# Sigmoid branch gates of the last retention head: the later feature pairs go through the seven-product chain

A Trainium2 kernel in Tile, reviewed for correctness before it was run.

## The reference

~~~python
import jax, jax.numpy as jnp
from jax import lax
import numpy as np
D_MODEL = 1024
BATCH = 1
SEQ = 512
DEPTH = 1
N_META = 16
CHUNK = 128
PAD = CHUNK - N_META
RET_HEADS = 4
RET_DK = D_MODEL // RET_HEADS
RET_DV = 2 * RET_DK
SB_HEADS = D_MODEL // 64
SB_DH = 64
D_FF = -(-8 * D_MODEL // (3 * 256)) * 256
ROPE_BASE = 10000.0
NORM_EPS = 1e-6
GN_EPS = 1e-5
PROJ_SPLIT = (
    RET_HEADS * RET_DK,
    RET_HEADS * RET_DK,
    RET_HEADS * RET_DV,
    RET_HEADS * RET_DV,
    SB_HEADS * SB_DH,
    SB_HEADS * SB_DH,
    SB_HEADS * SB_DH,
    D_MODEL,
    D_MODEL,
)
PROJ_WIDTH = sum(PROJ_SPLIT)
kernel_name = "hybrid_retention_stickbreaking_block"
def rmsnorm(x, g):
    xf = x.astype(jnp.float32)
    y = xf * lax.rsqrt(jnp.mean(xf * xf, axis=-1, keepdims=True) + NORM_EPS)
    return (y * g.astype(jnp.float32)).astype(x.dtype)
def rotary(x, pos):
    half = x.shape[-1] // 2
    inv = ROPE_BASE ** (-jnp.arange(half, dtype=jnp.float32) / half)
    ang = pos[:, None] * inv[None, :]
    cos, sin = jnp.cos(ang), jnp.sin(ang)
    x1, x2 = x[..., :half], x[..., half:]
    return jnp.concatenate([x1 * cos - x2 * sin, x1 * sin + x2 * cos], axis=-1)
def retention_chunkwise(q, k, v):
    B, H, Lp, dk = q.shape
    dv = v.shape[-1]
    n = Lp // CHUNK
    log_g = jnp.log1p(-(2.0 ** (-5.0 - jnp.arange(H, dtype=jnp.float32))))
    idx = jnp.arange(CHUNK, dtype=jnp.float32)
    diff = idx[:, None] - idx[None, :]
    decay = jnp.where(diff >= 0, jnp.exp(log_g[:, None, None] * jnp.maximum(diff, 0.0)), 0.0)
    zeta = jnp.exp(log_g[:, None] * (CHUNK - 1.0 - idx))[:, :, None]
    xi = jnp.exp(log_g[:, None] * (idx + 1.0))[:, :, None]
    g_chunk = jnp.exp(log_g * CHUNK)[:, None, None]
    qc = q.reshape(B, H, n, CHUNK, dk)
    kc = k.reshape(B, H, n, CHUNK, dk)
    vc = v.reshape(B, H, n, CHUNK, dv)
    scores = jnp.einsum('bhncd,bhnsd->bhncs', qc, kc) * decay[:, None]
    inner = jnp.einsum('bhncs,bhnse->bhnce', scores, vc)
    def step(state, inp):
        q_i, k_i, v_i = inp
        cross = jnp.einsum('bhcd,bhde->bhce', q_i, state) * xi
        state = g_chunk * state + jnp.einsum('bhsd,bhse->bhde', k_i, v_i * zeta)
        return state, cross
    s0 = jnp.zeros((B, H, dk, dv), jnp.float32)
    _, cross = lax.scan(step, s0, (qc.transpose(2, 0, 1, 3, 4), kc.transpose(2, 0, 1, 3, 4), vc.transpose(2, 0, 1, 3, 4)))
    out = inner + cross.transpose(1, 2, 0, 3, 4)
    return out.reshape(B, H, Lp, dv)
def head_groupnorm(y):
    mu = jnp.mean(y, axis=-1, keepdims=True)
    var = jnp.mean(jnp.square(y - mu), axis=-1, keepdims=True)
    return (y - mu) * lax.rsqrt(var + GN_EPS)
def stick_breaking(q, k, v):
    Lp, d = q.shape[2], q.shape[3]
    scale = d ** -0.5
    outs = []
    for i in range(Lp // CHUNK):
        lk = (i + 1) * CHUNK
        q_blk = q[:, :, i * CHUNK:lk]
        k_pre, v_pre = k[:, :, :lk], v[:, :, :lk]
        z = jnp.einsum('bhtd,bhsd->bhts', q_blk, k_pre) * scale
        t_pos = i * CHUNK + jnp.arange(CHUNK)
        s_pos = jnp.arange(lk)
        valid = (s_pos[None, :] < t_pos[:, None]) & (s_pos[None, :] >= PAD)
        log_not = jnp.where(valid, jax.nn.log_sigmoid(-z), 0.0)
        after = lax.cumsum(log_not, axis=3, reverse=True) - log_not
        a = jnp.where(valid, jnp.exp(jax.nn.log_sigmoid(z) + after), 0.0)
        outs.append(jnp.einsum('bhts,bhse->bhte', a, v_pre))
    return jnp.concatenate(outs, axis=2)
def hybrid_mixer(hn, w_in, w_ret_out, w_sb_out, w_out):
    B, L, _ = hn.shape
    dtype = hn.dtype
    proj = hn @ w_in
    rq, rk, rv, rg, sq, sk, sv, ga, gb = jnp.split(proj, list(np.cumsum(PROJ_SPLIT)[:-1]), axis=-1)
    def heads(t, h):
        t = t.reshape(B, L, h, -1).transpose(0, 2, 1, 3).astype(jnp.float32)
        return jnp.pad(t, ((0, 0), (0, 0), (PAD, 0), (0, 0)))
    def merge_heads(t):
        t = t[:, :, PAD:]
        return t.transpose(0, 2, 1, 3).reshape(B, L, -1)
    pos = jnp.arange(L + PAD, dtype=jnp.float32) - PAD
    q_r = rotary(heads(rq, RET_HEADS), pos) * (RET_DK ** -0.5)
    k_r = rotary(heads(rk, RET_HEADS), pos)
    y_ret = head_groupnorm(retention_chunkwise(q_r, k_r, heads(rv, RET_HEADS)))
    y_ret = (jax.nn.silu(rg.astype(jnp.float32)) * merge_heads(y_ret)).astype(dtype) @ w_ret_out
    y_sb = merge_heads(stick_breaking(heads(sq, SB_HEADS), heads(sk, SB_HEADS), heads(sv, SB_HEADS)))
    y_sb = y_sb.astype(dtype) @ w_sb_out
    merged = jax.nn.sigmoid(ga) * y_ret + jax.nn.sigmoid(gb) * y_sb
    return merged @ w_out
def swiglu(hn, w_ffn_in, w_ffn_out):
    a, b = jnp.split(hn @ w_ffn_in, 2, axis=-1)
    return (jax.nn.silu(a) * b) @ w_ffn_out
def setup_inputs(seed: int = 0) -> dict:
    key = jax.random.key(seed)
    ks = jax.random.split(key, 12)
    f32 = jnp.float32
    nrm = lambda k, shape, fan: jax.random.normal(k, shape, f32) * (fan ** -0.5)
    gain = lambda k: 1.0 + 0.02 * jax.random.normal(k, (DEPTH, D_MODEL), f32)
    return {
        "x": jax.random.normal(ks[0], (BATCH, SEQ, D_MODEL), f32),
        "meta_tokens": jax.random.normal(ks[1], (N_META, D_MODEL), f32),
        "w_in": nrm(ks[2], (DEPTH, D_MODEL, PROJ_WIDTH), D_MODEL),
        "w_ret_out": nrm(ks[3], (DEPTH, RET_HEADS * RET_DV, D_MODEL), RET_HEADS * RET_DV),
        "w_sb_out": nrm(ks[4], (DEPTH, SB_HEADS * SB_DH, D_MODEL), SB_HEADS * SB_DH),
        "w_out": nrm(ks[5], (DEPTH, D_MODEL, D_MODEL), D_MODEL),
        "w_ffn_in": nrm(ks[6], (DEPTH, D_MODEL, 2 * D_FF), D_MODEL),
        "w_ffn_out": nrm(ks[7], (DEPTH, D_FF, D_MODEL), D_FF),
        "norm_mix_pre": gain(ks[8]),
        "norm_mix_post": gain(ks[9]),
        "norm_ffn_pre": gain(ks[10]),
        "norm_ffn_post": gain(ks[11]),
    }
def reference(x, meta_tokens, w_in, w_ret_out, w_sb_out, w_out, w_ffn_in, w_ffn_out,
              norm_mix_pre, norm_mix_post, norm_ffn_pre, norm_ffn_post):
    B = x.shape[0]
    meta = jnp.broadcast_to(meta_tokens.astype(x.dtype)[None], (B, N_META, x.shape[-1]))
    h = jnp.concatenate([meta, x], axis=1)
    for l in range(DEPTH):
        mix = hybrid_mixer(rmsnorm(h, norm_mix_pre[l]), w_in[l], w_ret_out[l], w_sb_out[l], w_out[l])
        h = h + rmsnorm(mix, norm_mix_post[l])
        ff = swiglu(rmsnorm(h, norm_ffn_pre[l]), w_ffn_in[l], w_ffn_out[l])
        h = h + rmsnorm(ff, norm_ffn_post[l])
    return h[:, N_META:]
_drawn_inputs = setup_inputs
def setup_inputs(seed=0):
    import zlib
    import numpy as np
    out = dict(_drawn_inputs(seed))
    spreads = {}
    factors = {'norm_mix_post': 3.466, 'norm_ffn_pre': 3.518, 'norm_ffn_post': 4.904}
    for name, (base, spread) in spreads.items():
        noise = np.random.default_rng([zlib.crc32(name.encode()), seed]).standard_normal(out[name].shape)
        drawn = base * np.exp(spread * noise) if base else spread * noise
        out[name] = __import__('jax').numpy.asarray(drawn.astype(out[name].dtype))
    for name, factor in factors.items():
        out[name] = (out[name] * factor).astype(out[name].dtype)
    return out
~~~

## The kernel before

This version passed the check below.

Parts that the change does not touch are left out, as marked.

~~~python
from contextlib import ExitStack
import numpy as np
import concourse.bass as bass
import concourse.tile as tile
from concourse import mybir
from concourse.masks import make_identity
from concourse._compat import with_exitstack
F32 = mybir.dt.float32
F32R = mybir.dt.float32r
AF = mybir.ActivationFunctionType
ALU = mybir.AluOpType
PSUM = bass.MemoryType.PSUM
P = 128
NM = 16
T = 512
L = NM + T
NT = T // P
D = 1024
KD = D // P
RH, DK, DV = 4, 256, 512
SH, DH = 16, 64
FF = 2816
NF = FF // P
O_RQ, O_RK, O_RV, O_RG = 0, 1024, 2048, 4096
O_SQ, O_SK, O_SV, O_GA, O_GB = 6144, 7168, 8192, 9216, 10240
LS = "left"
RS = "right"
# ... lines 28 to 46 left out
):
    nc = tc.nc
    x, out = x[0], out[0]
    w_in, w_ret_out, w_sb_out = w_in[0], w_ret_out[0], w_sb_out[0]
    w_out, w_ffn_in, w_ffn_out = w_out[0], w_ffn_in[0], w_ffn_out[0]
    ps_p = ctx.enter_context(tc.tile_pool(name="ps_p", bufs=2, space=PSUM))
    ps_b = ctx.enter_context(tc.tile_pool(name="ps_b", bufs=2, space=PSUM))
    ps_ac = ctx.enter_context(ExitStack())
    ps_a = ps_ac.enter_context(tc.tile_pool(name="ps_a", bufs=2, space=PSUM))
    third, turns_p = [], [0]
    def bank_p():
        turns_p[0] += 1
        pool = third[0] if third and turns_p[0] % 3 == 0 else ps_p
        return pool.tile([P, 512], F32, tag="p", name="pp")
    def bank_a():
        return ps_a.tile([P, 2, 512], F32, tag="a", name="pa")
    def bank_b():
        return ps_b.tile([P, 512], F32, tag="b", name="pb")
    cst = ctx.enter_context(tc.tile_pool(name="cst", bufs=1, side=LS, reuse_waits="tile"))
    wraw = ctx.enter_context(tc.tile_pool(name="wraw", bufs=4, side=LS, reuse_waits="tile"))
    wun = ctx.enter_context(tc.tile_pool(name="wun", bufs=5, side=LS, reuse_waits="tile"))
    ident = cst.tile([P, P], F32, name="ident")
    make_identity(nc, ident)
    nhalf = cst.tile([P, 1], F32, name="nhalf")
# ... lines 71 to 73 left out
    def keep(ins):
        return tc.keep_in_program_order(ins) if pinned[0] else ins
    def mm(*args, **kw):
        return keep(nc.tensor.matmul(*args, **kw))
# ... lines 78 to 88 left out
    def stand_behind(ins, prev):
        if prev is not None:
            order = mybir.DependencyInfo(mybir.DependencyClass.NoSync, mybir.DependencyReason.DATA)
            tc.add_manual_dep(ins.ins, prev.ins.name, order, reason="turns")
    def raw_of(src):
        raw = wraw.tile([P, src.shape[0] // P, src.shape[1]], F32, tag="raw", name="raw")
        nc.sync.dma_start(raw, src.rearrange("(k p) c -> p k c", p=P))
        return raw
    def load_units(src, kn, cn, views, wun=wun):
        raws = [raw_of(src[ks * P : (ks + kl) * P, cs : cs + cl]) for ks, kl, cs, cl in views]
        res = []
        for raw, (ks, kl, cs, cl) in zip(raws, views):
            wh = wun.tile([P, kl, cl], F32R, tag="wh", name="wh")
            wl = wun.tile([P, kl, cl], F32R, tag="wl", name="wl")
# ... lines 103 to 132 left out
    H, KH = T // 2, KD // 2
    class Tokens:
# ... lines 135 to 139 left out
        def room(self, pool):
            self.th = pool.tile([P, 4, KH, H], F32R, name="th", bufs=1)
            self.tl = pool.tile([P, 4, KH, H], F32R, name="tl", bufs=1)
            for n in range(4):
                self.sums[n + 1] = (self.th[:, n], self.tl[:, n])
        def row_steps(self, k, t, u):
# ... lines 146 to 156 left out
            nc.scalar.activation(self.th[:, :, k, :], t, AF.Copy)
            self.owed[k] = lambda: lo_of(self.tl[:, :, k, :], t, self.th[:, :, k, :])
        def operand(self, name):
            h, l = self.quarter(int(name[1]) - 1, int(name[2]) - 1) if name[0] == "b" else self.sums[int(name[1])]
            return (lambda k: h[:, k, :]), (lambda k: l[:, k, :])
    PRODUCTS = [("a11", "b11"), ("a12", "b21"), ("s2", "t2"), ("s3", "t3"), ("s1", "t1"), ("s4", "b22"), ("a22", "t4")]
    def wun_split(v):
        wh = wun.tile([P, v.shape[1], v.shape[2]], F32R, tag="wh", name="wh")
        wl = wun.tile([P, v.shape[1], v.shape[2]], F32R, tag="wl", name="wl")
        split(wh, wl, v)
        return wh, wl
    def feat_quarters(src, sums, pin=False):
# ... lines 169 to 171 left out
        x = sums.tile([P, KD, P], F32, tag="st", name="st")
        y = sums.tile([P, KD, P], F32, tag="st", name="st")
# ... lines 174 to 179 left out
        a, c, b, d = wun_split(raw1), wun_split(y), wun_split(x), wun_split(A22)
        cut = lambda u, k: (u[0][:, k, :], u[1][:, k, :])
        return dict(a11=cut(a, f), a12=cut(a, g), s2=cut(b, f), s3=cut(b, g), s1=cut(c, f), s4=cut(c, g), a22=d)
    def tok_quarters(src, sums=None):
# ... lines 184 to 187 left out
        u["a12"] = wun_split(A12)
        if sums is None:
            u["a22"] = wun_split(A22)
            nc.gpsimd.tensor_tensor(A22, A21, A22, op=ALU.add)
# ... lines 192 to 196 left out
        x = sums.tile([P, KH, 256], F32, tag="st", name="st")
        y = sums.tile([P, KH, 256], F32, tag="st", name="st")
# ... lines 199 to 203 left out
        return u
    def seven(product, bank1, bank2, ub, after=lambda n: None):
        n = ub.shape[-1]
        p1 = bank1()
# ... lines 208 to 225 left out
    def feat_seven(u, tok, ub):
        def product(n, dst):
            a, b = PRODUCTS[n]
            feat_mm(dst, u[a], *tok.operand(b), KH)
        one = iter([bank_p, bank_p, lambda: bank_a()[:, 0, :]])
        seven(product, lambda: next(one)()[:, :H], lambda: bank_b().rearrange("p (a b) -> p a b", a=2), ub)
    def tok_seven(u, tok, ub, done, after=lambda n: None):
        def product(name, dst, more=False, last=False):
            a, b = name
            xh, xl = tok.operand(b)
            for s in range(2):
                ts_ = slice(s * P, (s + 1) * P)
                tok_mm(dst[:, s * 256 : (s + 1) * 256], [u[a]], lambda k: xh(k)[:, ts_], lambda k: xl(k)[:, ts_], first=not more and s == 0, last=True, skip_group_check=True)
        def add(d, p):
            nc.vector.tensor_tensor(d, p, d, op=ALU.add)
# ... lines 241 to 262 left out
        done(1, 0, pa)
    def feat_chain(u, tok, q, beside):
        banks = {}
        def product(name, bank, more=False):
# ... lines 267 to 290 left out
    hn = hpool.enter_context(tc.tile_pool(name="hn", bufs=1, side=LS, reuse_waits="tile"))
    hT = hn.tile([P, KD, L], F32R, name="hT")
    hL = hn.tile([P, KD, L], F32R, name="hL")
    xm = hn.tile([P, KD, 48], F32R, name="xm")
# ... lines 295 to 306 left out
    NGE = 3
    spill = ctx.enter_context(tc.tile_pool(name="spill", bufs=1, space=bass.MemoryType.DRAM))
    mS_d = spill.tile([P, KD, T], F32, name="mS_d")
    gb_d = spill.tile([P, KD, T], F32, name="gb_d")
    ga_d = spill.tile([P, NGE, T], F32, name="ga_d")
    tpc = ExitStack()
    tpool = tpc.enter_context(tc.tile_pool(name="tpool", bufs=1, side=LS, reuse_waits="tile"))
    tokens = Tokens(hT, hL, NM)
    tokens.room(tpool)
    s2y = ExitStack()
    ypool = s2y.enter_context(tc.tile_pool(name="ypool", bufs=1, side=RS, reuse_waits="tile"))
    ysb = ypool.tile([P, KD, T], F32, name="ysb")
    class Work:
        def __init__(self):
            self.items, self.cur, self.units = [], None, {}
        def add(self, load, steps):
            self.items.append((load, steps))
        def step(self):
            while True:
                if self.cur is None:
                    if not self.items:
                        return 0
# ... lines 329 to 336 left out
                except StopIteration:
                    self.cur = None
        def drain(self):
            while self.step():
# ... lines 341 to 370 left out
    with tc.tile_pool(name="s2", bufs=2, side=RS, reuse_waits="tile") as s2:
        for t, n, b in (("vs", 256, 1), ("mg", P, 1), ("mx", P, 1), ("vt", NT * 4 * P, 2), ("go", T, 2), ("am", T, 1)):
            s2.tile([P, n], F32, tag=t, name=t, bufs=b)
        for j in range(NT):
            if j % 2:
                s2.tile([P, 2 * NM + (2 * j + 1) * P], F32, tag=f"sp{j // 2}", name="sp", bufs=2)
            for t in ("ah", "al"):
                s2.tile([P, T - j * P], F32, tag=f"{t}{j}", name=t, bufs=1 + (j > 1))
        mask = s2.tile([P, L], F32, name="mask", bufs=1)
        nc.gpsimd.memset(mask, 0.0)
        nc.gpsimd.tensor_copy(mask[:, T - P + NM :], ident)
        vms = [s2.tile([P, 4, P], F32R, name=f"vm{i}", bufs=1) for i in range(2)]
        for vm in vms:
            nc.gpsimd.memset(vm.bitcast(F32), 0.0)
        xmd = s2.tile([P, KD, 64], F32R, name="xmd", bufs=1)
        NS = 3
        sms = []
        for i in range(NS):
            t = s2.tile([P, L + 2], F32, name=f"sm{i}", bufs=1)
            nc.gpsimd.memset(t[:, L : L + 2], 0.0)
            sms.append(t)
        both = s2.tile([P, T], F32R, tag="am", name="am", bufs=1)
# ... lines 393 to 395 left out
        class Values:
            def __init__(self, c):
                self.c = c
            def load(self):
                c = self.c
                src = w_in[:, O_SV + 256 * c : O_SV + 256 * (c + 1)]
                self.vt = vts[c] = s2.tile([P, NT, 4, P], F32R, tag="vt", name="vt")
                self.units = load_units(src, KD, 256, [(0, 4, 0, 256), (4, 4, 0, 256)])
            def begin(self):
                c = self.c
                src = w_in[:, O_SV + 256 * c : O_SV + 256 * (c + 1)]
                self.vt = vts[c] = s2.tile([P, NT, 4, P], F32R, tag="vt", name="vt")
                self.raws = [raw_of(src[4 * P * i : 4 * P * (i + 1), :]) for i in range(2)]
                self.units = []
            def take(self, i):
                raw = self.raws[i]
                u = [wun.tile([P, 4, 256], F32R, tag=n, name=n) for n in ("wh", "wl")]
                self.units.append(u)
                tc.keep_in_program_order(nc.scalar.activation(u[0], raw, AF.Copy))
                return lambda: tc.keep_in_program_order(lo_of(u[1], raw, u[0]))
            def part(self, js):
                vt = self.vt
                for j in js:
                    ps = bank_p()[:, :256]
                    t0 = NM + j * P
                    yield from tok_steps(ps, self.units, lambda k: hT[:, k, t0 : t0 + P], lambda k: hL[:, k, t0 : t0 + P])
                    pv = ps.rearrange("p (h d) -> p h d", h=4)
                    split(vt[:, j, :, 0:DH], vt[:, j, :, DH:], pv)
            def tail(self, bank=bank_p):
# ... lines 425 to 432 left out
                vs = s2.tile([32, 256], F32, tag="vs", name="vs", bufs=1)
# ... lines 434 to 440 left out
            def first(self):
                return (self.load, lambda _: self.part((0, 1)))
            def second(self):
                def steps(_):
                    yield from self.part((2, 3))
                    yield from self.tail()
                return (lambda: None, steps)
        kl0 = s2.tile([P, 2, 264], F32R, name="kl0", bufs=1)
        nc.gpsimd.memset(kl0[64:128].bitcast(F32), 0.0)
        kl1s = [s2.tile([P, 2, 264], F32R, name=f"kl1{i}", bufs=1) for i in range(2)]
        for kl in kl1s:
            nc.gpsimd.memset(kl[0:64].bitcast(F32), 0.0)
        qks, key_copies = {}, []
        flat = lambda t: t.rearrange("p a b -> p (a b)")
        def qk_work(work, p, bank=bank_p, what="qk"):
            def q_load():
                return feat_units(w_in[:, O_SQ + P * p : O_SQ + P * (p + 1)])
            def q_steps(us):
                ps = bank()
                yield from feat_steps(ps, us[0], xtok, ltok)
                qa = s2.tile([P, T], F32R, tag="qa", name="qa")
                qb = s2.tile([P, T], F32R, tag="qb", name="qb")
# ... lines 463 to 467 left out
            def k_load():
                return feat_units(w_in[:, O_SK + P * p : O_SK + P * (p + 1)])
            def k_steps(us):
                ka = s2.tile([P, 2, 264], F32R, tag="ka", name="ka", bufs=1)
                kb = s2.tile([P, 2, 264], F32R, tag="kb", name="kb")
                kl1 = kl1s[p % 2]
                for i in range(2):
                    cs = slice(264 * i, 264 * (i + 1))
                    pk = bank()[:, :264]
                    yield from feat_steps(pk, us[0], lambda k: hT[:, k, cs], lambda k: hL[:, k, cs])
                    nc.scalar.activation(ka[0:64, i], pk[0:64], AF.Copy)
                    nc.scalar.activation(ka[64:128, i], pk[0:64], AF.Copy)
# ... lines 480 to 489 left out
        def gate_tile():
            if s3_pool:
                return s3_pool[0].tile([P, 2, T], F32, tag="gb", name="go", bufs=2)[:, 0]
            return s2.tile([P, T], F32, tag="go", name="go", bufs=2)
        def gate_work(work, off, f, dst):
            def load():
                return feat_units(w_in[:, off + P * f : off + P * (f + 1)])
            def steps(us):
                ps = bank_p()
                yield from feat_steps(ps, us[0], xtok, ltok)
                g = gate_tile()
                nc.scalar.activation(g, ps, AF.Sigmoid)
                nc.sync.dma_start(dst[:, f, :], g)
            work.add(load, steps)
        cnt, two_sp = [0], [None]
        def score(p, hd, i):
            qs, kd, kl = qks[p]
# ... lines 507 to 509 left out
            ts_ = slice(i * P, (i + 1) * P)
            w = 264 if n > 512 else n
            parts = [slice(c, c + w) for c in range(0, n, w)]
            zs = []
# ... lines 514 to 520 left out
            if i % 2:
                two_sp[0] = s2.tile([P, 2 * n - P], F32, tag=f"sp{i // 2}", name="sp", bufs=2)
            sp2 = two_sp[0]
            sp = sp2[:, n - P :] if i % 2 else sp2[:, :n]
            for z, cs in zip(zs, parts):
                nc.scalar.activation(sm[:, r0 + cs.start : r0 + cs.stop], z, AF.Sigmoid, scale=-0.125)
                nc.scalar.activation(sp[:, cs], z, AF.Sigmoid, scale=0.125)
            rev = sm[:, r0:L][:, ::-1]
            nc.vector.tensor_tensor_scan(rev, rev, mask[:, r0:][:, ::-1], 0.0, op0=ALU.mult, op1=ALU.max)
            nc.vector.tensor_tensor(sp, sp, sm[:, r0 + 1 : L + 1], op=ALU.mult)
            return sp, sp2
        def split_meta(att):
            g = s2.tile([P, NT, 32], F32R, tag="mg", name="mg", bufs=1)
            for i in range(0, NT, 2):
                two = slice(i, i + 2)
                m = att[i][1][:, : 2 * (NM + (i + 1) * P)].rearrange("p (a b) -> p a b", a=2)[:, :, 0:NM]
                nc.gpsimd.tensor_copy(g[:, two, 0:NM], m)
                nc.gpsimd.tensor_tensor(g[:, two, NM:], m, g[:, two, 0:NM].bitcast(F32), op=ALU.subtract)
            return g
        def turn_meta(hd, g):
            x = s2.tile([P, NT, 32], F32, tag="mx", name="x", bufs=1)
# ... lines 542 to 545 left out
        def turn(j, att):
# ... lines 547 to 550 left out
            ah = s2.tile([P, w], F32R, tag=f"ah{j}", name="ah", bufs=1 + (j > 1))
            al = s2.tile([P, w], F32R, tag=f"al{j}", name="al", bufs=1 + (j > 1))
            split(ah, al, pt[:, :w])
            return ah, al
        def values(p, hd, aT):
# ... lines 556 to 559 left out
            for n, j in enumerate((3, 2, 1, 0)):
                for t in range(2):
                    mm(y[:, j * P :], vt[:, j, hl, :], aT[j][t], start=False, stop=(n == NT - 1 and t == 1))
            a, b = (slice(0, 64), slice(64, 128)) if hd == 0 else (slice(64, 128), slice(0, 64))
            nc.scalar.activation(ysb[a, p, :], y[b], AF.Copy)
            nc.vector.tensor_tensor(ysb[a, p, :], y[a], ysb[a, p, :], op=ALU.add)
        NPAIR = SH // 2
# ... lines 567 to 579 left out
        def head(p, hd):
            q, g = (p, 1) if hd == 0 else (p + 1, 0)
            ahead = ((1.0, z, 3), (1.3, t, 3), (1.3, t, 2)) if hd == 0 else ((1.3, t, 3), (1.3, t, 2), (1.0, z, 3))
            seq = (*ahead, (1.3, z, 2), (0.2, t, 1), (0.8, z, 1), (1.2, tm, 0), (1.8, t, 0), (1.4, z, 0), (1.2, pv, 0))
            return [
                (w, lambda fn=fn, i=i: fn(q, g, i) if fn is z else fn(p, hd, i)) for w, fn, i in seq if fn is not z or q < NPAIR
            ]
        grow = s2.tile([KD, P], F32, tag="mg", name="grow", bufs=1)
        gcol = s2.tile([P, KD], F32, name="gcol", bufs=1)
# ... lines 589 to 591 left out
        def xload(i):
            if i == NT:
                nc.sync.dma_start(xts[i][:NM], meta)
            else:
                nc.sync.dma_start(xts[i], x[i * P : (i + 1) * P, :])
        def norm(i):
            n = NM if i == NT else P
            xt = xts[i]
            junk = bank_a().rearrange("p a b -> p (a b)")
            ss = rss[i] = cst.tile([P, 1], F32, name=f"ss{i}")
            if i == 0:
                so = cst.tile([P, 1], F32, name="so")
                jv = s2.tile([P, 512], F32, tag="qb", name="jv")
# ... lines 605 to 614 left out
        def innorm(i):
            n = NM if i == NT else P
            c0 = 0 if i == NT else NM + i * P
            xt, ss = xts[i], rss[i]
            for j in range(2):
                hx = s2.tile([P, 512], F32, tag="qb", name="hx")
# ... lines 621 to 627 left out
        def first_tile(v):
# ... lines 629 to 632 left out
            for j in range(2):
                hx = s2.tile([P, 512], F32, tag="qb", name="hx")
# ... lines 635 to 654 left out
        zeros = s2.tile([P, T], F32R, tag="qa", name="zeros")
# ... lines 656 to 675 left out
        def first_bank():
            kp.append(None)
            return bank_a()[:, 0, :] if len(kp) > 1 else bank_p()
        qk_work(work, 0, first_bank)
        for j in range(NT):
# ... lines 681 to 696 left out
        ps_x = ps_ac.enter_context(tc.tile_pool(name="ps_x", bufs=3, space=PSUM))
        third.append(ps_ac.enter_context(tc.tile_pool(name="ps_q", bufs=1, space=PSUM)))
        def bank_x():
            return ps_x.tile([P, 512], F32, tag="x", name="px")
        FILL = [["b1", "b2"], ["b3"], ["v", "b4"], ["v"], ["v", "b5"], ["v"], ["b6", "b7"], ["a0", "a1"]]
        LATE = ["a2"]
        def fill(work, p, es):
            cols = 0
            for e in es:
# ... lines 706 to 709 left out
                elif e == "v":
                    work.add(*halves[0].second())
                    cols += KD * (3 * 512 + 2 * 256)
                else:
                    off, dst = (O_GB, gb_d) if e[0] == "b" else (O_GA, ga_d)
                    gate_work(work, off, int(e[1]), dst)
                    cols += KD * 3 * T
            return cols
        halves = [None]
        work = Work()
        fill(work, 0, ["b0"])
        qk_work(work, 1, what="q")
        done = [0.0, 0]
        def run(pieces, cols):
            total = sum(w for w, _ in pieces)
            for w, fn in pieces:
                fn()
                done[0] += cols * w / total
                while done[1] < round(done[0]):
                    done[1] += work.step()
        run([(3.0, lambda: None)] + [(1.0, lambda i=i: z(0, 0, i)) for i in (3, 2, 1, 0)], 2 * KD * 3 * T)
        turns += [None, *key_copies[0:2]]
        for p in range(NPAIR):
            cols = 0
# ... lines 734 to 743 left out
    with tc.tile_pool(name="s3", bufs=1, side=RS, reuse_waits="tile") as s3:
        s3.tile([P, 2, T], F32, tag="gb", name="gb", bufs=2)
        def all_rows():
            for k in range(KH):
                t = s3.tile([P, 4, H], F32, tag="ts", name="ts", bufs=2)
                yield from tokens.row_steps(k, t, s3.tile([P, H], F32, tag="tu", name="tu", bufs=2))
        token_sums = all_rows()
        yh = s3.tile([P, KD, T], F32R, name="yh")
        yl = s3.tile([P, KD, T], F32R, name="yl")
# ... lines 753 to 760 left out
        ps_a = ps_ac.enter_context(tc.tile_pool(name="ps_a", bufs=2, space=PSUM))
        pinned[0] = False
        for f in range(0, KD, 2):
            if f:
                us = feat_units(w_sb_out[:, P * f : P * (f + 2)])
            gb = s3.tile([P, 2, T], F32, tag="gb", name="gb", bufs=2)
            nc.sync.dma_start(gb, gb_d[:, f : f + 2, :])
            for e in range(2):
                ps = bank_p()
                feat_mm(ps, us[e], lambda k: yh[:, k, :], lambda k: yl[:, k, :])
                nc.vector.tensor_tensor(gb[:, e, :], ps, gb[:, e, :], op=ALU.mult)
                for _ in range(6):
                    next(token_sums, None)
                if f + e in (2, 4, 6, 7):
                    tc.keep_in_program_order(tokens.owed.pop(min(tokens.owed))())
            nc.sync.dma_start(mS_d[:, f : f + 2, :], gb)
            split_in_order[0] = f == 0
    s2y.close()
    s4c = ExitStack()
    RT = 3
    s4 = s4c.enter_context(tc.tile_pool(name="s4", bufs=2, side=RS, reuse_waits="tile"))
    s4.tile([P, L], F32R, tag="qk", name="qk", bufs=8)
    cosT = s4.tile([P, L], F32, name="cosT", bufs=1)
    sinT = s4.tile([P, L], F32, name="sinT", bufs=1)
    nc.scalar.dma_start(cosT, rot[0])
    nc.scalar.dma_start(sinT, rot[1])
    xm2 = s4.tile([P, KH, 48], F32R, name="xm2", bufs=1)
    nc.vector.memset(xm2[:, :, 16:32].bitcast(F32), 0.0)
    rvm = s4.tile([80, DV], F32R, name="rvm", bufs=1)
    nc.vector.memset(rvm.bitcast(F32), 0.0)
    smt = s4.tile([80, T], F32R, name="smt", bufs=1)
    nc.vector.memset(smt.bitcast(F32), 0.0)
    for j in range(NT):
        for n in ("sh", "sl"):
            s4.tile([P, T - j * P], F32R, tag=f"{n}{j}", name=n, bufs=1)
    s4.tile([P, L], F32, tag="dec", name="dec", bufs=1)
    s4.tile([P, 3, 512], F32, tag="ub", name="ub", bufs=1)
    s4.tile([P, NT, DV], F32, tag="g", name="g", bufs=1)
    acc = s4.tile([P, KD, T], F32, name="acc", bufs=1)
    for n in ("vh", "vl"):
        s4.tile([P, NT, DV], F32R, tag=n, name=n, bufs=1)
    s4.tile([P, KH, 256], F32, tag="st", name="st")
    xd = s4.tile([P, L], F32, tag="rt", name="xd", bufs=RT)[:, : 2 * KH * NM].rearrange("p (a b c) -> p a b c", a=2, b=KH)
# ... lines 804 to 814 left out
    def rv_proj(h):
        u = tok_quarters(w_in[:, O_RV + DV * h : O_RV + DV * (h + 1)], s4 if h else None)
        ub = s4.tile([P, 3, 512], F32, tag="ub", name="ub", bufs=1)
        vs = s4.tile([P, L], F32, tag="rt", name="vs", bufs=RT)[:NM, :DV]
        def meta_part(n):
            c = 0 if n == 1 else 1
            ps, cs = bank_b()[:48, :256], slice(256 * c, 256 * (c + 1))
            ws = ((xm[:, 0:KH], u["a11"]), (xm[:, KH:KD], u["a12"])) if c == 0 else ((xm[:, 0:KH], u["s1"]), (xm2, u["a22"]))
            for i, (m, w) in enumerate(ws):
                for k in range(KH):
# ... lines 825 to 828 left out
        vh = s4.tile([P, NT, DV], F32R, tag="vh", name="vh", bufs=1)
        vl = s4.tile([P, NT, DV], F32R, tag="vl", name="vl", bufs=1)
        def done(c, t, v):
            dst = lambda o: o[:, 2 * t : 2 * t + 2, 256 * c : 256 * (c + 1)]
            split(dst(vh), dst(vl), v.rearrange("p (a b) -> p a b", a=2))
        tok_seven(u, tokens, ub, done, after=meta_part)
        split(rvm[0:16, :], rvm[64:80, :], vs)
        nc.scalar.activation(rvm[32:48, :], rvm[0:16, :].bitcast(F32), AF.Copy)
        return [(vh[:, j, :], vl[:, j, :]) for j in range(NT)]
    def rotate(x1, x2, c, s, shp, hl):
        def tmp():
            t = s4.tile([P, L], F32, tag="rt", name="rt", bufs=RT)
# ... lines 841 to 851 left out
    def qk_tile():
        return s4.tile([P, L], F32R, tag="qk", name="qk", bufs=8)
    def ret_qk(h):
        uq = feat_quarters(w_in[:, O_RQ + DK * h : O_RQ + DK * (h + 1)], s4)
        uk = feat_units(w_in[:, O_RK + DK * h : O_RK + DK * (h + 1)])
        pks = []
        def keys(e):
            pk = bank_a()
            pks.append(pk[:, :, :264])
            for i in range(2):
                cs = slice(264 * i, 264 * (i + 1))
                feat_mm(pk[:, i, :264], uk[e], lambda k: hT[:, k, cs], lambda k: hL[:, k, cs])
        pq = s4.tile([P, 3, 512], F32, tag="ub", name="ub", bufs=1)
        feat_chain(uq, tokens, pq, lambda: keys(0))
        q = [(qk_tile(), qk_tile()) for _ in range(2)]
        idf = lambda t: t[:, :T]
        rotate(pq[:, 0, :], pq[:, 1, :], cosT[:, NM:], sinT[:, NM:], idf, [(a[:, :T], b[:, :T]) for a, b in q])
        keys(1)
        k = [(qk_tile(), qk_tile()) for _ in range(2)]
        two = lambda t: t.rearrange("p (a b) -> p a b", a=2)
        rotate(pks[0], pks[1], two(cosT), two(sinT), two, [(two(a), two(b)) for a, b in k])
        return q, k
    def ret_scores(h, q, k):
        st = []
        dec = s4.tile([P, L], F32, tag="dec", name="dec", bufs=1)
# ... lines 877 to 883 left out
        tmm = s4.tile([P, T], F32, tag="rt", name="tm", bufs=RT)
        nc.vector.tensor_tensor(tmm[:NM], pb[:NM], dec[0:NM, NM:], op=ALU.mult)
        tms = {}
        for j in range(NT):
# ... lines 888 to 897 left out
            if j < 3:
                tm = s4.tile([P, T], F32, tag="rt", name="tm", bufs=RT)
# ... lines 900 to 903 left out
        for j in range(NT):
            w = T - j * P
            sh = s4.tile([P, w], F32R, tag=f"sh{j}", name="sh", bufs=1)
            sl = s4.tile([P, w], F32R, tag=f"sl{j}", name="sl", bufs=1)
# ... lines 908 to 910 left out
    def ret_pv(h, st, vts, us, gts):
        for i in range(NT):
            y = bank_b() if i else bank_a()[:, 0, :]
            mm(y, smt[:, i * P : (i + 1) * P], rvm, start=True, stop=False)
            for j in range(i + 1):
# ... lines 916 to 921 left out
            stt = s4.tile([P, 6], F32, tag="bn", name="bn")
            nc.vector.bn_stats(stt, y)
            mv = s4.tile([P, 2], F32, tag="mv", name="mv")
            nc.vector.bn_aggr(mv, stt)
            rs = s4.tile([P, 1], F32, tag="rs", name="rs")
            rstd_of(rs, mv[:, 1:2], 1e-5, 1.0)
            yn = s4.tile([P, DV], F32, tag="rt", name="yn", bufs=RT)
            nc.vector.tensor_scalar(yn, y, mv[:, 0:1], rs, op0=ALU.subtract, op1=ALU.mult)
            nc.vector.tensor_tensor(gts[i], yn, gts[i], op=ALU.mult)
    def ret_gate(u):
        ub = s4.tile([P, 3, 512], F32, tag="ub", name="ub", bufs=1)
        g = s4.tile([P, NT, DV], F32, tag="g", name="g", bufs=1)
        def done(c, t, v):
            dst = g[:, 2 * t : 2 * t + 2, 256 * c : 256 * (c + 1)]
            nc.scalar.activation(dst, v.rearrange("p (a b) -> p a b", a=2), AF.Silu)
        tok_seven(u, tokens, ub, done)
        return [g[:, i, :] for i in range(NT)]
    def ret_T(gts):
# ... lines 940 to 948 left out
    def ret_out(h, yT, done):
        for c in range(2):
            src = w_ret_out[DV * h : DV * (h + 1), 512 * c : 512 * (c + 1)]
            us = load_units(src, 4, 512, [(0, 4, 0, 256), (0, 4, 256, 256)])
            for f in range(4 * c, 4 * c + 4):
                wh, wl = us[(f % 4) // 2]
                fs = slice((f % 2) * P, (f % 2 + 1) * P)
                ps = bank_p()
                feat_mm(ps, (wh[:, :, fs], wl[:, :, fs]), lambda k: yT[k][0], lambda k: yT[k][1], 4)
                done(f, ps)
    def first(f, ps):
        nc.scalar.activation(acc[:, f, :], ps, AF.Copy)
    def add(f, ps):
        nc.vector.tensor_tensor(acc[:, f, :], ps, acc[:, f, :], op=ALU.add)
    vts = rv_proj(0)
    for h in range(RH):
        q, k = ret_qk(h)
        us = tok_quarters(w_in[:, O_RG + DV * h : O_RG + DV * (h + 1)], s4)
        st = ret_scores(h, q, k)
        gts = ret_gate(us)
        ret_pv(h, st, vts, us, gts)
        yT = ret_T(gts)
        if h + 1 < RH:
            vts = rv_proj(h + 1)
            ret_out(h, yT, first if h == 0 else add)
        else:
            gall = [s4.tile([P, 4, T], F32, tag=t, name="ga", bufs=1) for t in ("vh", "vl")]
            ga = [gall[f // 4][:, f % 4, :] for f in range(KD)]
            base = []
            for f in range(0, KD, 2):
                mb = s4.tile([P, 2, T], F32, tag="st", name="mb")
                nc.sync.dma_start(mb, mS_d[:, f : f + 2, :])
                base += [mb[:, 0, :], mb[:, 1, :]]
                def gate(f):
                    nc.vector.tensor_tensor(acc[:, f, :], acc[:, f, :], ga[f], op=ALU.mult)
                    nc.vector.tensor_tensor(acc[:, f, :], acc[:, f, :], base[f], op=ALU.add)
                for e in range(f, f + 2):
                    if e < NGE:
                        nc.sync.dma_start(ga[e], ga_d[:, e, :])
                    else:
                        (u,) = feat_units(w_in[:, O_GA + P * e : O_GA + P * (e + 1)])
                        ps = bank_p()
                        feat_mm(ps, u, xtok, ltok)
                        nc.scalar.activation(ga[e], ps, AF.Sigmoid)
                    gate(e)
            def merge(f, ps):
                t = s4.tile([P, L], F32, tag="rt", name="mg", bufs=RT)[:, :T]
                nc.vector.tensor_tensor(t, ps, ga[f], op=ALU.mult)
                nc.vector.tensor_tensor(t, t, acc[:, f, :], op=ALU.add)
                split(hT[:, f, NM:], hL[:, f, NM:], t)
            ret_out(h, yT, merge)
    s4c.close()
    tpc.close()
    s6 = ctx.enter_context(tc.tile_pool(name="s6", bufs=1, side=RS, reuse_waits="tile"))
    h2 = s6.tile([P, NT, D], F32, name="h2")
    s6c = ExitStack()
    sst = s6c.enter_context(tc.tile_pool(name="sst", bufs=2, side=RS, reuse_waits="tile"))
    n2 = s6c.enter_context(tc.tile_pool(name="n2", bufs=1, side=RS, reuse_waits="tile"))
    nT = n2.tile([P, KD, T], F32R, name="nT")
    nL = n2.tile([P, KD, T], F32R, name="nL")
    with tc.tile_pool(name="s6w", bufs=4, side=RS, reuse_waits="tile") as s6w, tc.tile_pool(
        name="s6t", bufs=2, side=RS, reuse_waits="tile"
    ) as s6t:
        gpost = s6t.tile([P, D], F32, name="gpost", bufs=1)
        gffn = s6t.tile([P, D], F32, name="gffn", bufs=1)
        us = [tok_units(w_out[:, 0:512]), tok_units(w_out[:, 512:1024], wun=s6w)]
        nc.sync.dma_start(gpost, g_mix_post.to_broadcast([P, D]))
        for i in range(NT):
            nc.sync.dma_start(h2[:, i, :], x[i * P : (i + 1) * P, :])
        nc.sync.dma_start(gffn, g_ffn_pre.to_broadcast([P, D]))
        def col(name):
            return s6t.tile([P, 1], F32, tag=name, name=name, bufs=4)
        st = {}
        def out_half(i, c):
            t0 = NM + i * P
            if c == 0:
                st[i] = (s6t.tile([P, D], F32, tag="mix", name="mix", bufs=4), [col("sc0"), col("sc1")])
            mix, sc = st[i]
            cs = slice(512 * c, 512 * (c + 1))
            ps = bank_b() if i < 2 and c == 0 else bank_p()
            tok_mm(ps, us[c], lambda k: hT[:, k, t0 : t0 + P], lambda k: hL[:, k, t0 : t0 + P])
            sq = s6t.tile([P, 512], F32, tag="sq", name="sq")
            nc.scalar.activation(sq, ps, AF.Square, scale=D**-0.5, accum_out=sc[c])
            nc.vector.tensor_tensor(mix[:, cs], ps, gpost[:, cs], op=ALU.mult)
        def norms(i):
# ... lines 1034 to 1037 left out
            for c in range(2):
                cs = slice(512 * c, 512 * (c + 1))
                nc.vector.scalar_tensor_tensor(h2[:, i, cs], mix[:, cs], rs, h2[:, i, cs], op0=ALU.mult, op1=ALU.add)
                sq = s6t.tile([P, 512], F32, tag="sq", name="sq")
# ... lines 1042 to 1055 left out
        def turn_sums(i):
            half = lambda i, j: st[i][0][:, 512 * j : 512 * (j + 1)]
            sub = lambda d, p, q: nc.vector.tensor_tensor(d, p, q, op=ALU.subtract)
            t1, t2, t3, t4 = half(i, 0), half(i + 2, 1), half(i + 2, 0), half(i, 1)
            sub(t1, t3, t1)
# ... lines 1061 to 1076 left out
        tn = ctx.enter_context(tc.tile_pool(name="tn", bufs=1, side=LS, reuse_waits="tile"))
# ... lines 1078 to 1084 left out
        def begin(f, b, cs):
            feat_mm(early[f][:, b, cs], ffn0[b][f], lambda k: nT[:, k, cs], lambda k: nL[:, k, cs])
        for cs in (slice(0, H), slice(H, T)):
            for f, b in begun:
                begin(f, b, cs)
    gp = ctx.enter_context(tc.tile_pool(name="gp", bufs=1, side=LS, reuse_waits="tile"))
    NPF, REST = NF // 2, 4
    gt = gp.tile([P, NPF, 4, H], F32, name="gt")
    gs = {}
    def gate_split(f):
        gs[f] = [gp.tile([P, T], F32R, tag=n, name=n, bufs=REST + 2) for n in ("gh", "gl")]
        split(*gs[f], gt[:, f // 2, 2 * (f % 2) : 2 * (f % 2) + 2, :].rearrange("p t n -> p (t n)"))
    with tc.tile_pool(name="s7", bufs=2, side=RS, reuse_waits="tile") as s7:
        for f2 in range(NPF):
            if f2 == 0:
                for e in range(2):
                    f = 2 * f2 + e
                    ps = early[f]
                    s = s7.tile([P, T], F32, tag="ub", name="s")
                    nc.scalar.activation(s, ps[:, 0, :], AF.Silu)
                    nc.vector.tensor_tensor(gt[:, f2, 2 * e : 2 * e + 2, :], *[v.rearrange("p (t n) -> p t n", t=2) for v in (ps[:, 1, :], s)], op=ALU.mult)
                continue
            ua, ub_ = [feat_quarters(w_ffn_in[:, o + 256 * f2 : o + 256 * (f2 + 1)], sst, f2 == 1) for o in (0, FF)]
            qa, qb = [s7.tile([P, 4, H], F32, tag="ub", name="ub") for _ in range(2)]
            feat_seven(ua, ntok, qa)
# ... lines 1110 to 1114 left out
    ps_c = ctx.enter_context(tc.tile_pool(name="ps_c", bufs=4, space=PSUM))
    def bank_c():
        return ps_c.tile([P, 512], F32, tag="c", name="pc")
    with tc.tile_pool(name="s8", bufs=2, side=RS, reuse_waits="tile") as s8:
        gfin = s8.tile([P, D], F32, name="gfin", bufs=1)
        nc.scalar.dma_start(gfin, g_ffn_post.to_broadcast([P, D]))
        banks = [(f(), f()) for f in (bank_p, bank_b, bank_c, bank_c)]
        def col(name):
            return s8.tile([P, 1], F32, tag=name, name=name, bufs=NT)
        def rows(f2):
            raws = [raw_of(w_ffn_out[f * P : (f + 1) * P, :]) for f in (2 * f2, 2 * f2 + 1)]
            res = []
            for e in range(2):
                gate_split(2 * f2 + e)
                wh = wun.tile([P, D], F32R, tag="wh", name="wh")
                wl = wun.tile([P, D], F32R, tag="wl", name="wl")
# ... lines 1131 to 1148 left out
        for i in range(NT):
            sc, fo = [col("sc0"), col("sc1")], s8.tile([P, D], F32, tag="fo", name="fo")
            for c in range(2):
# ... lines 1152 to 1154 left out
                sq = s8.tile([P, 512], F32, tag="sq", name="sq")
# ... lines 1156 to 1160 left out
                nc.vector.tensor_tensor(fo[:, cs], banks[i][c], gfin[:, cs], op=ALU.mult)
            for c0, c1, queue in ((0, 512, nc.sync), (512, D, nc.sync)) if i < NT - 1 else ((0, 512, nc.sync), (512, 768, nc.scalar), (768, D, nc.sync)):
                cs = slice(c0, c1)
                nc.vector.scalar_tensor_tensor(fo[:, cs], fo[:, cs], rs, h2[:, i, cs], op0=ALU.mult, op1=ALU.add)
                queue.dma_start(out[i * P : (i + 1) * P, cs], fo[:, cs])
_INS = [
    "x", "meta_tokens", "w_in", "w_ret_out", "w_sb_out", "w_out", "w_ffn_in", "w_ffn_out",
    "norm_mix_pre", "norm_mix_post", "norm_ffn_pre", "norm_ffn_post",
]
_OUTS = [((1, T, D), "float32")]
def _tables():
    half = DK // 2
    inv = 10000.0 ** (-np.arange(half, dtype=np.float64) / half)
    inv = inv.astype(np.float32)
    ang = (inv[:, None] * np.arange(L, dtype=np.float32)[None, :]).astype(np.float32).astype(np.float64)
    rot = np.stack([np.cos(ang), np.sin(ang)]).astype(np.float32)
    lg = np.log1p(-(2.0 ** (-5.0 - np.arange(RH, dtype=np.float64))))
    diff = np.arange(L)[None, :] - np.arange(P)[:, None]
    dec = np.where(diff >= 0, np.exp(lg[:, None, None] * np.maximum(diff, 0)[None]), 0.0) * DK**-0.5
    return rot, dec.astype(np.float32)
def kernel(**inputs):
# ... lines 1182 to 1189 left out
    for name, a in given:
        arrays[f"in_{name}_dram"] = a
        args.append(nc.dram_tensor(f"in_{name}_dram", a.shape, _mybir.dt.from_np(a.dtype), kind="ExternalInput").ap())
    for i, (shape, dtype) in enumerate(_OUTS):
        dt = _mybir.dt.from_np(np.dtype(dtype))
        args.append(nc.dram_tensor(f"out_{i}_dram", shape, dt, kind="ExternalOutput").ap())
# ... lines 1196 to 1200 left out
~~~

## The change

In the last retention head, gate features 4 to 7 were each projected by a full-width three-term matmul. The change computes them two features at a time with the seven-product scheme already used for the retention queries, reusing the token sums that are still resident, so the tensor engine does less work. The chain writes its four quarters straight into the gate tile, and one in-place sigmoid finishes both features. Features 0 to 2 still come from the spilled copy, and feature 3 keeps the direct projection.

~~~diff
--- before.py
+++ after.py
@@ -984,13 +984,17 @@
                     nc.vector.tensor_tensor(acc[:, f, :], acc[:, f, :], base[f], op=ALU.add)
                 for e in range(f, f + 2):
                     if e < NGE:
                         nc.sync.dma_start(ga[e], ga_d[:, e, :])
-                    else:
+                    elif f < 4:
                         (u,) = feat_units(w_in[:, O_GA + P * e : O_GA + P * (e + 1)])
                         ps = bank_p()
                         feat_mm(ps, u, xtok, ltok)
                         nc.scalar.activation(ga[e], ps, AF.Sigmoid)
+                    elif e == f:
+                        two = gall[f // 4][:, f % 4 : f % 4 + 2, :]
+                        feat_chain(feat_quarters(w_in[:, O_GA + P * f : O_GA + P * (f + 2)], s4), tokens, two, lambda: None)
+                        nc.scalar.activation(two, two, AF.Sigmoid)
                     gate(e)
             def merge(f, ps):
                 t = s4.tile([P, L], F32, tag="rt", name="mg", bufs=RT)[:, :T]
                 nc.vector.tensor_tensor(t, ps, ga[f], op=ALU.mult)
~~~

## The check

The check is the build for the chip, then a run in the instruction-level simulator with its race detector on. The run must end, and the outputs must be finite and agree with the reference within bounds. The ways it can end:

A. it passes
B. a data race: two accesses to the same memory (SBUF, PSUM or DRAM) that nothing orders, a PSUM bank conflict among them
C. a semaphore race: a wait that different increments can meet, or an increment or clear that is not ordered with a wait and can change what the wait sees
D. deadlock or hang: instructions wait on each other for ever, whether the build finds the cycle, the simulator stops, or the run times out
E. NaN or inf turns up in an output or on the way
F. wrong values: finite, but they differ from the reference by more than the check allows
G. a read of memory that was never written or still holds another tile's data, or an access out of bounds
H. the build refuses the kernel: no space, an operand or instruction that the hardware rules do not allow, or a check of the builder such as low-precision accumulation
I. the chip stops the program with an error

## The review, before the run

**Slots of tag `st` in pool `s4` (highest risk).** The pool is opened with `bufs=2`. The reservation `s4.tile([P, KH, 256], F32, tag="st", name="st")` gives no count of its own, so `st` has two slots of 1024 floats per partition. Two users now meet there:

- `mb = s4.tile([P, 2, T], F32, tag="st", name="mb")` is written by the DMA from `mS_d` at the top of each trip. It is read by `gate(f)` and `gate(f+1)` through `base`.
- `feat_quarters(..., s4)` allocates `x` and `y`, both with tag `st` and default bufs.

Before the change, this loop used `st` only for `mb`, so two slots were ample. The other users, `ret_qk` and `tok_quarters`, run when no `mb` is live.

Tracing the trips:

- **f=0:** `mb0` takes one slot, and gates 0 and 1 release it from DMA-loaded `ga`.
- **f=2:** `mb2` takes the other slot. Gate 2 uses a DMA and gate 3 uses `feat_units`, so it is released too.
- **f=4:** `mb4` is written first in code order and takes a slot. `feat_quarters` then needs `x` and `y`, which is three tiles for two slots.

`mb4` is released only after `gate(4)` and `gate(5)` have read `base[4]` and `base[5]`. `gate(4)` first multiplies by `ga[4]`, which the sigmoid over `two` produces. The sigmoid waits for `feat_chain`, which waits for the splits of both `x` and `y`.

Could `x` and `y` take turns in the one remaining slot? The return line puts s2 and s3 in `x`, and s1 and s4 in `y`. The usual recurrences are s1 = a21+a22, s2 = s1−a11 and s4 = a12−s2. The filling lines are not shown, but with these recurrences `x` reads `y` and `y` then reads `x`. Both must be live together, whichever is written first.

Reordering gives no escape, because tiles of one tag are first written in code order. The `mb4` load therefore cannot slip behind `x` and `y`. The cycle is: second sum tile → release of `mb4` → `gate(4)` → `ga[4]` → chain → second sum tile. The scheduler should find it during the build. Trip f=6 has the same shape.

**Destination shape.** `ret_qk` passes a `[P, 3, 512]` tile to `feat_chain`, while `two` is `[P, 2, T]`. The callers read only planes 0 and 1, and four quarters of 256 fill exactly two planes. If hidden lines use plane 2 as scratch, tracing would fail earlier with an index error. This is a small residual risk.

**Branch coverage.** e=0..2 load by DMA and e=3 takes `f < 4`. At e=4 and e=6 the pair is computed. At e=5 and e=7 nothing is computed, but `gate(e)` still runs after the pair. No gate is missed. The slice `f % 4 : f % 4 + 2` of `gall[1]` matches `ga[f]` and `ga[f+1]`.

**Token sums and `hT`.** `tpc.close()` comes after the loop, so `th`/`tl` are alive. `merge` overwrites `hT` only in the later `ret_out`, and those reads and writes are tracked.

**Weight units.** Four `wh`/`wl` pairs fit in `bufs=5`, as in `ret_qk`. The raws fit their four slots in the same way.

**PSUM.** The chain already runs under the same pools in `ret_qk`. An empty `beside` only removes the use of `bank_a` in `keys(0)`.

**In-place sigmoid.** It runs on one engine over the same elements, after the chain's tracked writes. No race is seen.

**Numerics.** The scheme and the split precision are the same as for the retention queries, followed by a sigmoid. The error is harmless.

**Least trust:** the two `st` slots at f=4, where the `mb` tile is held across `feat_quarters`. Loading `mb` after the chain, or giving `st` a third slot, would remove the cycle.

A 4%, B 1%, C 1%, D 87%, E 0%, F 1%, G 1%, H 5%, I 0%.

Forecast: D.

## The result

The version deadlocked.

~~~text
DeadlockException: Deadlock detected!
Tile raw_8420 (needed by I-8421, InstDMACopy from kernel.py::95) is waiting for a slot of tag 'raw' (without tag= or offset=, a tile's tag is its name) of pool 'wraw' (bufs=4); all of that tag's slots are held by raw_8168, raw_8170, raw_8295, raw_8297.
Tile st_8172 (needed by I-8176, InstTensorTensor from kernel.py::176) is waiting for a slot of tag 'st' (without tag= or offset=, a tile's tag is its name) of pool 's4' (bufs=2); all of that tag's slots are held by mb_8166, st_8173.
If the tiles on a line above must be live at the same time, raise bufs= for their tag or give some of them another tag.
  line 1200, in kernel: with _tile.TileContext(nc, schedule_with_timeline_sim=True) as tc:
~~~

## The repair

A later version passed the same check. Against the failing version:

~~~diff
--- before.py
+++ after.py
@@ -970,36 +970,36 @@
         yT = ret_T(gts)
         if h + 1 < RH:
             vts = rv_proj(h + 1)
             ret_out(h, yT, first if h == 0 else add)
         else:
             gall = [s4.tile([P, 4, T], F32, tag=t, name="ga", bufs=1) for t in ("vh", "vl")]
             ga = [gall[f // 4][:, f % 4, :] for f in range(KD)]
             base = []
             for f in range(0, KD, 2):
+                if f >= 4:
+                    two = gall[f // 4][:, f % 4 : f % 4 + 2, :]
+                    feat_chain(feat_quarters(w_in[:, O_GA + P * f : O_GA + P * (f + 2)], s4), tokens, two, lambda: None)
+                    nc.scalar.activation(two, two, AF.Sigmoid)
                 mb = s4.tile([P, 2, T], F32, tag="st", name="mb")
                 nc.sync.dma_start(mb, mS_d[:, f : f + 2, :])
                 base += [mb[:, 0, :], mb[:, 1, :]]
                 def gate(f):
                     nc.vector.tensor_tensor(acc[:, f, :], acc[:, f, :], ga[f], op=ALU.mult)
                     nc.vector.tensor_tensor(acc[:, f, :], acc[:, f, :], base[f], op=ALU.add)
                 for e in range(f, f + 2):
                     if e < NGE:
                         nc.sync.dma_start(ga[e], ga_d[:, e, :])
                     elif f < 4:
                         (u,) = feat_units(w_in[:, O_GA + P * e : O_GA + P * (e + 1)])
                         ps = bank_p()
                         feat_mm(ps, u, xtok, ltok)
                         nc.scalar.activation(ga[e], ps, AF.Sigmoid)
-                    elif e == f:
-                        two = gall[f // 4][:, f % 4 : f % 4 + 2, :]
-                        feat_chain(feat_quarters(w_in[:, O_GA + P * f : O_GA + P * (f + 2)], s4), tokens, two, lambda: None)
-                        nc.scalar.activation(two, two, AF.Sigmoid)
                     gate(e)
             def merge(f, ps):
                 t = s4.tile([P, L], F32, tag="rt", name="mg", bufs=RT)[:, :T]
                 nc.vector.tensor_tensor(t, ps, ga[f], op=ALU.mult)
                 nc.vector.tensor_tensor(t, t, acc[:, f, :], op=ALU.add)
                 split(hT[:, f, NM:], hL[:, f, NM:], t)
             ret_out(h, yT, merge)
     s4c.close()
     tpc.close()
~~~

## Which parts matter

Each of these was run through the same check:

- only the part of the repair at lines 979 to 979 (from `mb = s4.tile([P, 2, T], F32, tag="st", name="mb")`) of the failing version: deadlocked, as before
- only the part of the repair at lines 993 to 996 (from `elif e == f:`) of the failing version: was refused by the build ("  line 1196, in kernel: with _tile.TileContext(nc, schedule_with_timeline_sim=True) as tc:")

## Why

The fault is one line order inside the loop. A trip at f=4 or f=6 first writes `mb = s4.tile([P, 2, T], F32, tag="st", name="mb")` and only then, under `elif e == f:`, calls `feat_quarters(..., s4)`. That call makes two more tiles of the same tag: `x = sums.tile([P, KD, P], F32, tag="st", name="st")` and the same for `y`. Pool `s4` has `bufs=2`, and no `st` tile asks for more, so three tiles meet two slots.

**Which trip.** Trips f=0 and f=2 never call `feat_quarters`, so f=4 is the first with this demand. The demand at f=6 is the same, so f=6 could not be the one to stop after f=4 had passed. `mb_8166` is therefore the `mb` of f=4, and `st_8172` and `st_8173` are the two sum tiles of that trip. By the order of the `tile()` calls they are `x` and `y`.

**Code order.** `mb_8166` is written first. Then `st_8173` takes the second slot. Then I-8176, from line 176 inside `feat_quarters`, wants to write `st_8172` and finds no slot. The later readers come after that:

- `wun_split(y)` and `wun_split(x)`
- the chain
- `nc.scalar.activation(two, two, AF.Sigmoid)`
- `gate(4)` and `gate(5)`, which read `base[4]` and `base[5]`

**Who waits for whom.** `st_8172` needs a slot. `mb_8166` frees its slot only after both gates. `gate(4)` multiplies by `ga[4]`, which the sigmoid makes. The sigmoid needs the chain, and the chain needs the split of `x`, which is `st_8172` itself. The other holder, `st_8173`, would have to go before I-8176 to help. The message shows that it does not. Lines 174 to 179 are left out, so the exact instruction that keeps it is not seen. The usual sums, where s2 is s1 minus a block, would explain it.

**The `raw` line.** `raw_8420` comes after all four of its holders in the numbering. `raw_8168` and `raw_8170` stand between `mb_8166` and `st_8172`, so they belong to the stuck call, whose sums cannot finish. `raw_8295` and `raw_8297` fit the next call, at f=6, loaded ahead, with `raw_8420` as the first load of `ret_out`. That assignment is a reading of the numbers, not proved. This wait follows from the `st` cycle; raising `wraw` would leave that cycle standing.

**The repair.** It moves the three-line pair computation above `mb`, under `if f >= 4:`, and deletes the `elif e == f:` branch. At f=4 the sum tiles now take their slots from `mb` of f=0 and f=2. The gates of those tiles use spilled values and one direct projection, neither of which needs the chain. `mb` of f=4 then waits for a sum tile, which the splits release. At f=6 the sums may wait for `mb` of f=4, whose gates need the chain of f=4 but not these sums. The cycle is gone, so this is a cure and does not merely silence the check.

**The runs of parts.** Adding the early block alone keeps the old call after `mb`, and it deadlocked as before. Computing early is therefore not enough; with two `st` slots, no call may remain while `mb` is held. Deleting the branch alone was refused by the build. No cause is printed, but `ga[4]` to `ga[7]` then have no writer, which would explain it. Both parts are needed, and the repair contains nothing else.

A third `st` slot was not run, and whether it would fit in SBUF is not shown.

## On a chip

The fault never reaches a chip: slots are assigned while the kernel is built, and the exception was raised under the line `with _tile.TileContext(nc, schedule_with_timeline_sim=True) as tc:`, so no program came out. This rests on the tool message; nothing shown tells what a chip would do with such an order of tiles.

## The review in hindsight

The review was right, and the tool's holders match it: `mb_8166` and one sum tile. The deciding step was the count at f=4, "`feat_quarters` then needs `x` and `y`, which is three tiles for two slots", followed by the chain from the release of `mb4` back through `gate(4)` to the sums. It also closed the escape by noting that the `mb4` load cannot slip behind `x` and `y`.

One link was an assumption: that `x` and `y` must be live together came from "the usual recurrences", since the filling lines are left out. The message bears it out, with `st_8173` held while `st_8172` waits.

The sentence "The raws fit their four slots in the same way" did not foresee the `raw` line in the message, but that wait follows from the `st` cycle. The doubt about a third plane in `feat_chain` is closed by the repaired version, which passes the same two-plane `two` and passed the check. Of the two remedies offered, loading `mb` after the chain is what the repair does; the third slot was not run.

## What to carry to other kernels

When a helper that makes tiles is called from a new place, list the tags it uses in each pool it draws from, with the number of tiles it needs live at once. Add the tiles of those tags that the caller already holds across the call, and compare the sum with `bufs`. If a held tile is released only by an instruction that needs the helper's result, too few slots make a cycle, and computing the result before writing the held tile takes that tile out of the cycle. When a deadlock message names several tags, look for the wait that closes on itself; the others may only be queued behind it.
